# A change to a kernel

A Trainium2 kernel in Tile. Each change is traced through the code before it is run; then its result is given, and at the end why.

## The inputs

From the reference program:

~~~python
D_MODEL = 1024
BATCH = 1
SEQ = 512
DEPTH = 1
GRID_W = 64
CTX_LEN = 256
HEAD_DIM = 64
A_HEADS = 8
A_KV_HEADS = 2
A_GROUP = A_HEADS // A_KV_HEADS
A_WIDTH = A_HEADS * HEAD_DIM
B_HEADS = 4
B_V_DIM = 2 * HEAD_DIM
B_WIDTH = B_HEADS * B_V_DIM
N_BRANCH = 2
A_Q_COLS = A_HEADS * HEAD_DIM
A_KV_COLS = A_KV_HEADS * HEAD_DIM
B_QK_COLS = B_HEADS * 2 * HEAD_DIM
IN_SPLIT = [A_Q_COLS, A_KV_COLS, A_KV_COLS, B_QK_COLS, B_QK_COLS, B_WIDTH, D_MODEL, D_MODEL]
IN_COLS = sum(IN_SPLIT)
IN_OFFSETS = [int(v) for v in np.cumsum(IN_SPLIT)[:-1]]
ROPE_THETA = 10000.0
AXIS_PAIRS = HEAD_DIM // 4
Q_BLOCK = 128
N_EXPERTS = 32
TOP_K = 4
D_EXPERT = D_MODEL
SWIGLU_LIMIT = 7.0
SWIGLU_ALPHA = 1.702
MOE_BLOCK = 128
N_MOD = 6
EPS = 1e-6
SUBLN_EPS = 1e-5
kernel_name = "hybrid_gqa_diffattn_moe_dit_block"
~~~

The reference program's inputs, by name, type and shape:

~~~text
x: float32 [1, 512, 1024]
c: float32 [1, 1024]
ctx: float32 [1, 256, 1024]
c_ctx: float32 [1024]
w_ada: float32 [1, 1024, 6144]
b_ada: float32 [1, 6144]
norm_attn: float32 [1, 1024]
w_in: float32 [1, 1024, 4352]
q_norm_a: float32 [1, 64]
k_norm_a: float32 [1, 64]
q_norm_b: float32 [1, 64]
k_norm_b: float32 [1, 64]
lambda_q1: float32 [1, 64]
lambda_k1: float32 [1, 64]
lambda_q2: float32 [1, 64]
lambda_k2: float32 [1, 64]
subln_b: float32 [1, 128]
w_oa: float32 [1, 512, 1024]
w_ob: float32 [1, 512, 1024]
w_out: float32 [1, 1024, 1024]
norm_mlp: float32 [1, 1024]
router_w: float32 [1, 1024, 32]
router_b: float32 [1, 32]
w_gate: float32 [1, 32, 1024, 1024]
b_gate: float32 [1, 32, 1024]
w_up: float32 [1, 32, 1024, 1024]
b_up: float32 [1, 32, 1024]
w_down: float32 [1, 32, 1024, 1024]
b_down: float32 [1, 32, 1024]
~~~

## The kernel

This version passes the check below. Parts that the changes do not touch are left out, as marked.

~~~python
import math
from contextlib import ExitStack
import concourse.bass as bass
import concourse.tile as tile
from concourse import mybir
from concourse._compat import with_exitstack
FT = mybir.dt.float32
FR = mybir.dt.float32r
BF = mybir.dt.bfloat16
I32 = mybir.dt.int32
AF = mybir.ActivationFunctionType
OP = mybir.AluOpType
AX = mybir.AxisListType.X
PSUM = bass.MemoryType.PSUM
DRAM = bass.MemoryType.DRAM
T, TC, D, E = 512, 256, 1024, 32
NK = D // 128
HD = 64
EPS, SUBLN_EPS = 1e-6, 1e-5
LAM_INIT = 0.2
LIMIT, ALPHA = 7.0, 1.702
G_MAX = LIMIT / (1.0 + math.exp(-ALPHA * LIMIT))
QA, KA, VA, QB, KB, VB, GA, GB = 0, 512, 640, 768, 1280, 1792, 2304, 3328
# ... lines 24 to 29 left out
):
    nc = tc.nc
    PE, ACT, DVE, POOL, SP = nc.tensor, nc.scalar, nc.vector, nc.gpsimd, nc.sync
# ... lines 33 to 35 left out
    dram = ctx.enter_context(tc.tile_pool(name="dram", bufs=1, space=DRAM))
    h2d = dram.tile([T, D], FT, name="h2d")
    const = ctx.enter_context(tc.tile_pool(name="const", bufs=1))
    def open_pool(name, side=None, space=None, stack=None):
        s = stack if stack is not None else ctx
        kw = {}
        if side:
            kw["side"] = side
        if space:
            kw["space"] = space
        return s.enter_context(tc.tile_pool(name=name, bufs=1, **kw))
    def mm(o, l, r, start, stop):
        PE.matmul(o, l, r, start=start, stop=stop)
    def rep(ap, n):
        return ap[:, None, :].to_broadcast([ap.shape[0], n, ap.shape[1]])
    def col(ap, n):
        return ap[:, :, None].to_broadcast([ap.shape[0], ap.shape[1], n])
    marks = const.tile([128, 2, 128], FT, name="marks")
    SP.dma_start(marks, marks_in.rearrange("p (a q) -> p a q", a=2))
    ident = marks[:, 0]
    identr = const.tile([128, 128], FR, name="identr")
    DVE.tensor_copy(identr, ident)
    before = const.tile([128, 128], BF, name="before")
    DVE.tensor_copy(before, marks[:, 1])
    ones_b = const.tile([128, 128], BF, name="ones_b")
    DVE.memset(ones_b, 1.0)
    ones_f = const.tile([128, 128], FT, name="ones_f")
    DVE.memset(ones_f, 1.0)
    iota_e = const.tile([128, E], FT, name="iota_e")
    POOL.iota(iota_e, pattern=[[1, E]], base=0, channel_multiplier=0, allow_small_or_imprecise_dtypes=True)
    slots1 = const.tile([128, 128], FT, name="slots1")
    POOL.iota(slots1, pattern=[[1, 128]], base=1, channel_multiplier=0, allow_small_or_imprecise_dtypes=True)
    aux = const.tile([128, 4, 2, E], FT, name="aux")
    POOL.iota(aux[:, :, 0], pattern=[[128, 4], [0, E]], base=-T, channel_multiplier=1,
              allow_small_or_imprecise_dtypes=True)
    rkm = const.tile([128, 4, E], FT, name="rkm")
    Wov = const.tile([128, 4, E], FT, name="Wov")
    ones_e = const.tile([128, E], FT, name="ones_e")
    DVE.memset(ones_e, 1.0)
    cmax = const.tile([128, 1], I32, name="cmax")
    sil = const.tile([128, NK, 2], FT, name="sil")
# ... lines 77 to 79 left out
    wp = open_pool("wp", "left", stack=wst)
    acc = [gv.tile([128, D], FT, name=f"acc{j}") for j in range(2)]
    right = ExitStack()
    base = open_pool("base", "right", stack=right)
    gA = [base.tile([128, 4, T], FT, name=f"g{j}") for j in range(2)]
    yA = base.tile([128, 4, T], FT, name="y")
    rsq = base.tile([128, 4, 16], FT, name="rsq")
    gsub = base.tile([128, 1], FT, name="gsub")
    nlam = base.tile([128, 1], FT, name="nlam")
    cp = open_pool("cp", "right", stack=right)
    cTH = cp.tile([128, NK, TC], FR, name="cH")
    cTL = cp.tile([128, NK, TC], FR, name="cL")
    hst = ExitStack()
    hp = open_pool("hp", "right", stack=hst)
    hTH = hp.tile([128, NK, T], FR, name="hTH")
    hraw = [hp.tile([128, T], FT, name=f"l{k}") for k in range(NK)]
    rst = ExitStack()
    rop = open_pool("rop", "right", stack=rst)
    rope = rop.tile([128, 4, 2, 4, HD], FT, name="rope")
    gains = rop.tile([128, 4, HD], FT, name="gains")
    def load_raw(ap, a, b):
        raw = wp.tile([128, a, b], FT, name="wraw", bufs=3)
        SP.dma_start(raw, ap)
        return raw
    def split_w(raw, sub=None):
        a, b = raw.shape[1], raw.shape[2]
        h = wp.tile([128, a, b], FR, name="wh", bufs=4)
        l = wp.tile([128, a, b], FR, name="wl", bufs=4)
        ACT.copy(h, raw)
        (sub or DVE).tensor_sub(l, raw, h)
        return h, l
    def load_w(ap, a, b, sub=None):
        return split_w(load_raw(ap, a, b), sub)
    def rsqrt(pool, v, y, n, bufs=2):
        t = pool.tile([128, n], FT, name=f"rs_t{n}", bufs=bufs)
        DVE.tensor_scalar(y.bitcast(I32), v.bitcast(I32), 1, None, op0=OP.logical_shift_right)
        DVE.tensor_scalar(y.bitcast(I32), y.bitcast(I32), -1.0, float(0x5F3759DF), op0=OP.mult, op1=OP.add)
        for _ in range(3):
            DVE.scalar_tensor_tensor(t, y, -0.5, y, op0=OP.mult, op1=OP.mult)
            DVE.tensor_mul(t, t, v)
            DVE.scalar_tensor_tensor(y, t, 1.5, y, op0=OP.add, op1=OP.mult)
    start, pst = ExitStack(), ExitStack()
    sp = open_pool("sp", "left", stack=start)
    ps = open_pool("ps0", space=PSUM, stack=pst)
    cr = sp.tile([41, 128], FT, name="cr")
    SP.dma_start(cr, rows_in)
    chans = sp.tile([128, 8, HD], FT, name="h32", bufs=2)
    ACT.dma_start(chans, chans_in.to_broadcast([128, 8 * HD]).rearrange("p (j d) -> p j d", d=HD))
    rt = sp.tile([128, 2, 4, HD], FT, name="h32", bufs=2)
    ACT.dma_start(rt, rope_in.rearrange("p (a i d) -> p a i d", a=2, i=4))
    DVE.tensor_copy(gains, chans[:, 0:4])
    xin = sp.tile([128, 4, D], FT, name="xin")
    cin = sp.tile([128, 2, D], FT, name="cin")
    p_cols = ps.tile([128, 64], FT, name="pc", bufs=1)
    PE.transpose(p_cols[:, :41], cr, ident[:41, :41])
    cols = sp.tile([128, 41], FT, name="cols")
# ... lines 136 to 139 left out
    ACT.activation(s2, cc, AF.Tanh, scale=0.5)
    DVE.tensor_scalar(s2, s2, 0.5, 0.5, op0=OP.mult, op1=OP.add)
    DVE.tensor_mul(s2, s2, cc)
    sil4 = sp.tile([128, NK, 4], FT, name="sil4")
    DVE.memset(sil4, 0.0)
    silr = sp.tile([128, NK, 4], FR, name="silr")
# ... lines 146 to 149 left out
    ms = sp.tile([128, 8], FT, name="ms")
    rr = sp.tile([128, 8], FT, name="rr")
    def normalized(src, nt, o):
        v, r = ms[:, o:o + nt], rr[:, o:o + nt]
        junk = sp.tile([128, D], FT, name="junk", bufs=1)
        for i in range(nt):
            ACT.activation(junk, src[:, i], AF.Square, scale=1.0 / 32.0, accum_out=v[:, i:i + 1])
        DVE.tensor_scalar(v, v, EPS, None, op0=OP.add)
        rsqrt(sp, v, r, nt)
        for i in range(nt):
            DVE.tensor_scalar(src[:, i], src[:, i], r[:, i:i + 1], None, op0=OP.mult)
    le = sp.tile([128, 2], FT, name="le")
    lp = sp.tile([128, 2, HD], FT, name="lp")
    for a in range(2):
        DVE.tensor_mul(lp[:, a], chans[:, 4 + 2 * a], chans[:, 5 + 2 * a])
    DVE.reduce_sum(le, lp, axis=AX)
    ACT.activation(le, le, AF.Exp)
    DVE.tensor_sub(nlam, le[:, 1:2], le[:, 0:1])
    DVE.tensor_scalar(nlam, nlam, LAM_INIT, None, op0=OP.subtract)
# ... lines 169 to 175 left out
    def channels(ps, src, nt, k, dst, bufs):
        p = ps.tile([128, 4, 128], FT, name="ptr", bufs=bufs)
        for i in range(nt):
            PE.transpose(p[:, i], src[:, i, k * 128:(k + 1) * 128], ident)
        ACT.copy(dst, p[:, :nt].rearrange("p i t -> p (i t)"))
    p_mod = ps.tile([128, 4, 512], FT, name="pmod")
    p_mc = ps.tile([128, 16, 4], FT, name="pc", bufs=1)
    md = sp.tile([128, 16, 2], FT, name="md")
    def columns(hf):
        modr = sp.tile([4, 2, 512], FT, name="junk", bufs=1)
        for n in (2 * hf, 2 * hf + 1):
            (ACT.copy if n % 2 else DVE.tensor_copy)(modr[:, n % 2], p_mod[0:4, n])
            for j in range(4 * n, 4 * n + 4):
                PE.transpose(p_mc[:, j], modr[:, n % 2, (j % 4) * 128:(j % 4 + 1) * 128], ident[:4, :4])
        js = slice(8 * hf, 8 * hf + 8)
        pairs = p_mc[:, js].rearrange("p j (w a) -> p j w a", a=2)
        DVE.tensor_add(md[:, js], pairs[:, :, :, 0], col(cols[:, 24 + 8 * hf:32 + 8 * hf], 2))
        DVE.tensor_add(md[:, js], md[:, js], pairs[:, :, :, 1])
    for hf in range(2):
        for k in range(NK):
            w = w_ada[k * 128:(k + 1) * 128, hf * D:(hf + 1) * D].rearrange("p (o d) -> p o d", o=1)
            if k % 2:
                raw = sp.tile([128, 1, D], FT, name="araw", bufs=4)
# ... lines 199 to 217 left out
    def group_aps(c0, width):
        return [w_in[kc * 256:(kc + 1) * 256, c0:c0 + width].rearrange("(a p) c -> p a c", p=128) for kc in range(4)]
    def load_group(c0, width):
        return [load_w(ap, 2, width) for ap in group_aps(c0, width)]
# ... lines 222 to 225 left out
    Ac = sp.tile([128, NK, 2], FT, name="Ac")
    DVE.scalar_tensor_tensor(Ac, md[:, 8:16], 1.0, col(cols[:, 16:24], 2), op0=OP.add, op1=OP.mult)
    pst.close()
    def modulated(raw, k, w, H, L):
        n = raw.shape[1]
        h = sp.tile([128, 512], FT, name="h32", bufs=2)
        ACT.activation(H, raw, AF.Identity, bias=Bc[:, k, w:w + 1], scale=Ac[:, k, w:w + 1])
        POOL.tensor_scalar(h[:, :n], raw, Ac[:, k, w:w + 1], Bc[:, k, w:w + 1], op0=OP.mult, op1=OP.add)
        DVE.tensor_sub(L(), h[:, :n], H)
    hTL = []
    def low(k):
        hTL.append(hp.tile([128, T], FR, name=f"l{k}"))
        return hTL[k]
    def rows(i, k):
        if i < 4:
            return hTH[:, k, i * 128:(i + 1) * 128], hTL[k][:, i * 128:(i + 1) * 128]
        return cTH[:, k, (i - 4) * 128:(i - 3) * 128], cTL[:, k, (i - 4) * 128:(i - 3) * 128]
    def product3(p, h, l, wh, wl, first, last):
        mm(p, h, wh, first, False)
        mm(p, h, wl, False, False)
        mm(p, l, wh, False, last)
    def product3g(p, wh, wl, h, l, first, last):
        mm(p, wh, h, first, False)
        mm(p, wl, h, False, False)
        mm(p, wh, l, False, last)
    late = []
    def flush(n=0):
        while len(late) > n:
            late.pop(0)()
    def row_product(p, ws, width, i, ks):
        for k in ks:
            wh, wl = ws[k // 2][0][:, k % 2], ws[k // 2][1][:, k % 2]
            h, l = rows(i, k)
            product3(p[:, :width], h, l, wh, wl, k == 0, k == NK - 1)
    def project(ps, ws, width, tiles, done, lag=1, then=None):
        out = None
        for i in tiles:
            p = ps.tile([128, 512], FT, name="pp", bufs=6)
            row_product(p, ws, width, i, range(NK))
            if i == tiles[-1] and then:
                out = then()
            late.append(done(i, p))
            flush(lag)
        return out
    def qk_post(pp, p, nh, j, i, is_q, bufs=2):
        n = nh * HD
        src = p[:, :n]
        sq = pp.tile([128, 512], FT, name="sq", bufs=bufs)
        ACT.activation(sq[:, :n], src, AF.Square, scale=0.125)
        v = pp.tile([128, nh], FT, name=f"v{nh}", bufs=2)
        DVE.reduce_sum(v, sq[:, :n].rearrange("p (h d) -> p h d", d=HD), axis=AX)
        DVE.tensor_scalar(v, v, EPS, None, op0=OP.add)
        r = pp.tile([128, nh], FT, name=f"y{nh}", bufs=2)
        rsqrt(pp, v, r, nh)
        s3 = src.rearrange("p (h d) -> p h d", d=HD)
        o = pp.tile([128, 512], FT, name="qr", bufs=2)
# ... lines 282 to 292 left out
        S = rope[:, j, 1, i].rearrange("p (d two) -> p d two", two=2)
# ... lines 294 to 298 left out
    def split2(dst, src):
        ACT.copy(dst[:, :, 0], src)
        POOL.tensor_sub(dst[:, :, 1], src, dst[:, :, 0])
    def heads_transposed(ps, src, dst, i):
        for hh in range(2):
            pt = ps.tile([128, 4, 128], FR, name="ptr", bufs=2)
            for h in range(4):
                PE.transpose(pt[:, h], src[:, 4 * hh + h].rearrange("p a d -> p (a d)"), identr)
            ACT.copy(dst[:, 4 * hh:4 * hh + 4, i * 128:(i + 1) * 128], pt)
    pj = ExitStack()
    ps = open_pool("psA", space=PSUM, stack=pj)
    p_kva = [ps.tile([128, 512], FT, name="pp", bufs=6) for _ in range(6)]
    w_kva = []
    for kc in range(4):
# ... lines 313 to 317 left out
        if kc == 1:
            normalized(cin, 2, 4)
            craw = sp.tile([128, NK, TC], FT, name="xin")
# ... lines 321 to 329 left out
    QTA = [base.tile([128, 4, T], FR, name=f"g{2 + j}") for j in range(2)]
    KHA = ap_.tile([128, 2, T + TC], FR, name="KHA")
    KLA = ap_.tile([128, 2, T + TC], FR, name="KLA")
    VAs = ap_.tile([128, 6, 2, 128], FR, name="VAs")
    pp = open_pool("pp", "right", stack=pj)
    def qa_done(i, p):
        o = qk_post(pp, p, 8, 0, i, True)
        q2 = pp.tile([128, 8, 2, HD], FR, name="q2", bufs=2)
        split2(q2, o)
        def pe():
            for hh in range(2):
                pt = ps.tile([128, 4, 128], FR, name="ptr", bufs=2)
                for h in range(4):
                    PE.transpose(pt[:, h], q2[:, 4 * hh + h].rearrange("p a d -> p (a d)"), identr)
                ACT.copy(QTA[hh][:, :, i * 128:(i + 1) * 128], pt)
        return pe
    def kva_done(i, p):
# ... lines 347 to 351 left out
        k2 = pp.tile([128, 2, 2, 2, HD], FR, name="k2", bufs=4)
        ACT.copy(k2[:, 0], o4)
        POOL.tensor_sub(k2[:, 1], o4, k2[:, 0])
        def pe():
            pt = ps.tile([128, 2, 2, 128], FR, name="ptr", bufs=2)
            for hl in range(2):
                for h in range(2):
                    PE.transpose(pt[:, hl, h], k2[:, hl, h].rearrange("p a d -> p (a d)"), identr)
            ACT.copy(KHA[:, :, i * 128:(i + 1) * 128], pt[:, 0])
            ACT.copy(KLA[:, :, i * 128:(i + 1) * 128], pt[:, 1])
        return pe
    w_qa = load_group(QA, 512)
    for i in range(3):
        late.append(kva_done(i, p_kva[i]))
    for i in range(4):
        p = ps.tile([128, 512], FT, name="pp", bufs=6)
        row_product(p, w_qa, 512, i, range(NK))
        flush(max(3 - i, 1))
        if i < 3:
            late.append(kva_done(3 + i, p_kva[3 + i]))
        late.append(qa_done(i, p))
    at = ExitStack()
    def gate_raws(c0, m):
        return load_raw(w_in[:, c0 + m * 128:c0 + (m + 1) * 128].rearrange("(k p) c -> p k c", p=128), NK, 128)
    def gates(alloc, c0, dst, sub):
        nxt = split_w(gate_raws(c0, 0), sub)
        for m in range(NK):
            wh, wl = nxt
            p = alloc(m)
            for k in range(NK):
# ... lines 382 to 384 left out
                if k == NK - 1:
                    ACT.activation(dst[m // 4][:, m % 4], p, AF.Tanh, scale=0.5)
                if k % 2:
                    yield
    fill = gates(lambda m: ps.tile([128, T], FT, name="pp", bufs=6) if m == 0 else ps.tile([128, T], FT, name="pg", bufs=1),
                 GA, gA, POOL)
    for _ in range(3):
        next(fill)
    flush()
    next(fill)
    pj.close()
    tp = open_pool("tp", "right", stack=at)
    ps = open_pool("psB", space=PSUM, stack=at)
    def scores(ps, tp, q_of, kh, kl, rs, P, sm):
        S = ps.tile([128, 768], FT, name="S", bufs=2, padded_shape=[128, 1024])
        for n0, n1 in ((0, 512), (512, 768)):
            mm(S[:, n0:n1], q_of[0], kh[:, n0:n1], True, False)
            mm(S[:, n0:n1], q_of[1], kl[:, n0:n1], False, True)
        mx = tp.tile([128, 1], FT, name="mx", bufs=4)
        DVE.reduce_max(mx, S, axis=AX)
        nb = tp.tile([128, 1], FT, name="nb", bufs=4)
        DVE.tensor_scalar(nb, mx, rs, -1.0, op0=OP.mult, op1=OP.mult)
        ACT.activation(P, S, AF.Exp, bias=nb, scale=rs, accum_out=sm)
    def p_transposed(ps, Ps, kp):
        pt = ps.tile([128, 2, 256], FT, name="pt", bufs=2)
        for a in range(2):
            for qi in range(2):
                kt = 2 * kp + a
                PE.transpose(pt[:, a, qi * 128:(qi + 1) * 128], Ps[qi][:, kt * 128:(kt + 1) * 128], ident)
        return pt
    class UnitA:
        def __init__(self, qp, h):
            self.qp, self.h, self.kv, self.P, self.t = qp, h, h // 4, [], []
        def scores(self, qi):
            i, h = self.qp * 2 + qi, self.h
            P = tp.tile([128, 768], FT, name="P", bufs=6)
            sm = tp.tile([128, 1], FT, name="sm", bufs=4)
            qT = QTA[h // 4][:, h % 4, i * 128:(i + 1) * 128]
            scores(ps, tp, (qT, qT), KHA[:, self.kv], KLA[:, self.kv], rsq[:, i, h:h + 1], P, sm)
            r = tp.tile([128, 1], FT, name="r", bufs=4)
            DVE.reciprocal(r, sm)
            ACT.activation(P, P, AF.Copy, scale=r)
            self.P.append(P)
        def transpose(self, kp):
            pt = p_transposed(ps, self.P, kp)
            H = tp.tile([128, 2, 256], FR, name="ptH", bufs=3)
            L = tp.tile([128, 2, 256], FR, name="ptL", bufs=3)
            ACT.copy(H, pt)
            DVE.tensor_sub(L, pt, H)
            self.t.append((H, L))
        def values(self, kp):
            if kp == 0:
                self.yp = ps.tile([128, 256], FT, name="yp", bufs=1, padded_shape=[128, 512])
            H, L = self.t[kp]
            for a in range(2):
                kt = 2 * kp + a
                mm(self.yp, VAs[:, kt, self.kv], H[:, a], kt == 0, False)
                mm(self.yp, VAs[:, kt, self.kv], L[:, a], False, kt == 5)
        def end(self):
            tmp = tp.tile([64, 256], FT, name="ytmp", bufs=2)
            ACT.copy(tmp, self.yp[64:128])
            o = (self.h % 2) * 64
            DVE.tensor_add(yA[o:o + 64, self.h // 2, self.qp * 256:(self.qp + 1) * 256], self.yp[0:64], tmp)
# ... lines 448 to 469 left out
    a_stack.close()
    b_stack = ExitStack()
    bp = open_pool("bp", "left", stack=b_stack)
    KTB = bp.tile([128, 8, T + TC], FR, name="KTB")
    VBt = bp.tile([128, 6, 512], FT, name="VBt")
    pj = ExitStack()
    pp = open_pool("ppB", "right", stack=pj)
    ps = open_pool("psD", space=PSUM, stack=pj)
    def kb_done(i, p):
        o = qk_post(pp, p, 8, 3, i, False, 1)
        k2 = pp.tile([128, 8, 2, HD], FR, name="q2", bufs=2)
        split2(k2, o)
        return lambda: heads_transposed(ps, k2, KTB, i)
    def vb_done(i, p):
        ACT.copy(VBt[:, i], p)
        return lambda: None
    def qb_done(i, p):
        o = qk_post(pp, p, 8, 2, i, True, 1)
        POOL.tensor_copy(QBt[:, i], o.rearrange("p h d -> p (h d)"))
        return lambda: None
    w = project(ps, load_group(KB, 512), 512, range(6), kb_done, then=lambda: load_group(VB, 512))
    w = project(ps, w, 512, range(6), vb_done, then=lambda: load_group(QB, 512))
    QBt = cp.tile([128, 4, 512], FT, name="cH")
    project(ps, w, 512, range(4), qb_done)
    flush()
    gB = [base.tile([128, 4, T], FT, name=f"g{2 + j}") for j in range(2)]
    fill = gates(lambda m: ps.tile([128, T], FT, name="pp", bufs=6), GB, gB, DVE)
# ... lines 497 to 500 left out
    def ada_begin(a, j):
        POOL.memset(a, 0.0)
        SP.dma_start(a[0:1], b_ada[:, (2 + j) * D:(3 + j) * D])
    def ada_rest(a, j, k):
        raw = load_raw(w_ada[k * 128:(k + 1) * 128, (2 + j) * D:(3 + j) * D].rearrange("p (o d) -> p o d", o=1), 1, D)
        DVE.scalar_tensor_tensor(a, raw[:, 0], sil[:, k, 0:1], a, op0=OP.mult, op1=OP.add)
    def ada_end(ps, a, scale):
        for n in range(2):
            ns = slice(n * 512, (n + 1) * 512)
            p = ps.tile([128, 512], FT, name="po", bufs=2)
            mm(p, ones_f, a[:, ns], True, True)
            ACT.activation(a[:, ns], p, AF.Copy, scale=scale)
    ada_begin(acc[0], 0)
    ada_begin(acc[1], 1)
    g2 = ExitStack()
    ps = open_pool("psG", space=PSUM, stack=g2)
    for m in range(NK):
        ada_rest(acc[0], 0, m)
# ... lines 519 to 523 left out
    def out_raw(w, m2):
        return load_raw(w[:, m2 * 256:(m2 + 1) * 256].rearrange("(k p) c -> p k c", p=128), 4, 256)
    def out_products(alloc, w, yH, yL, done, sub):
        nxt = split_w(out_raw(w, 0), sub)
        for mi in range(NK):
# ... lines 529 to 532 left out
            for k in range(4):
# ... lines 534 to 538 left out
                yield
    ac = open_pool("ac", "right", stack=right)
    acc.append(ac.tile([128, D], FT, name="ac"))
    ada_begin(acc[2], 2)
    at = ExitStack()
    tp = open_pool("tpB", "right", stack=at)
    ps = open_pool("psE", space=PSUM, stack=at)
    yAH = tp.tile([128, 4, T], FR, name="yAH")
    yAL = tp.tile([128, 4, T], FR, name="yAL")
    s1 = tp.tile([128, 16], FT, name="s1")
    yv = ps.tile([128, 512], FT, name="yv", bufs=1)
    yp, pv = yv[:, 0:256], yv[:, 256:272]
    def queries(u):
        h, i0 = u.h, 2 * u.qp
        q4 = QBt[:, i0:i0 + 2, h * 128:(h + 1) * 128].rearrange("p i (m d) -> p m i d", m=2)
        qds = [tp.tile([128, 2, 2, 2, HD], FR, name=f"qd{hl}", bufs=1) for hl in range(2)]
        for m in range(2):
            q_dup = q4[:, m, :, None, :].to_broadcast([128, 2, 2, HD])
            ACT.copy(qds[0][:, m], q_dup)
            POOL.tensor_sub(qds[1][:, m], q_dup, qds[0][:, m])
        def pe():
            u.q = []
            for hl in range(2):
                QT = tp.tile([128, 2, 256], FR, name=f"qt{hl}", bufs=2)
                pq = ps.tile([128, 4, 128], FR, name="pt", bufs=2)
                for j in range(4):
                    PE.transpose(pq[:, j], qds[hl][:, j // 2, j % 2].rearrange("p a d -> p (a d)"), identr)
                ACT.copy(QT.rearrange("p m t -> p (m t)"), pq.rearrange("p i t -> p (i t)"))
                u.q.append(QT)
        return pe
    class UnitB:
        def __init__(self, h, qp):
            self.h, self.qp, self.P, self.t, self.pm = h, qp, [], [], []
        def scores(self, qi, m):
            i, h = self.qp * 2 + qi, self.h
            P = tp.tile([128, 768], FT, name="P", bufs=5)
            if m == 0:
                self.pm, self.sm = [], tp.tile([128, 1], FT, name="sm", bufs=4)
# ... lines 577 to 580 left out
            scores(ps, tp, (self.q[0][:, m, sl], self.q[1][:, m, sl]), kt, kt, rsq[:, i, rcol:rcol + 1], P,
                   self.sm if m else sums)
            self.pm.append(P)
            if m:
                r = tp.tile([128, 1], FT, name="r2", bufs=4)
                DVE.reciprocal(r, self.sm)
                DVE.scalar_tensor_tensor(r, sums, nlam, r, op0=OP.mult, op1=OP.mult)
                DVE.scalar_tensor_tensor(self.pm[0], P, r, self.pm[0], op0=OP.mult, op1=OP.add)
                self.P.append(self.pm[0])
        def transpose(self, kp):
            pt = p_transposed(ps, self.P, kp)
            F = tp.tile([128, 2, 256], FT, name="ptF", bufs=3)
            ACT.copy(F, pt)
            self.t.append(F)
        def values(self, kp):
            for a in range(2):
                kt = 2 * kp + a
                mm(yp, VBt[:, kt, self.h * 128:(self.h + 1) * 128], self.t[kp][:, a], kt == 0, kt == 5)
        def end(self):
            h, qp = self.h, self.qp
            if qp == 0:
                yBt[h] = tp.tile([128, T], FT, name="yB", bufs=1)
            ACT.copy(yBt[h][:, qp * 256:(qp + 1) * 256], yp)
            sq = tp.tile([128, 256], FT, name="sqB", bufs=1)
            ACT.activation(sq, yp, AF.Square)
            def pe():
                for qi in range(2):
                    i = qp * 2 + qi
                    mm(pv[:, 4 * h + i:4 * h + i + 1], sq[:, qi * 128:(qi + 1) * 128], ones_f[:, 0:1], True, True)
                if qp:
                    subln(h)
            late.append(pe)
    yBt = {}
    def subln(h):
        hs = slice(4 * h, 4 * h + 4)
        v = tp.tile([128, 4], FT, name="v4", bufs=2)
        t = tp.tile([128, 4], FT, name="t4", bufs=2)
        DVE.scalar_tensor_tensor(v, s1[:, hs], SUBLN_EPS, s1[:, hs], op0=OP.mult, op1=OP.mult)
        DVE.scalar_tensor_tensor(v, pv[:, hs], 1.0 / 128.0, v, op0=OP.mult, op1=OP.add)
        rsqrt(tp, v, t, 4)
        def pe():
            p = ps.tile([128, T], FT, name="pt", bufs=2)
            for i in range(4):
                mm(p[:, i * 128:(i + 1) * 128], t[:, i:i + 1].to_broadcast([128, 128]), ident, True, True)
            y = yBt[h]
            DVE.scalar_tensor_tensor(y, y, gsub, p, op0=OP.mult, op1=OP.mult)
            ACT.copy(yBH[:, h], y)
            DVE.tensor_sub(yBL[:, h], y, yBH[:, h])
        late.append(pe)
    def merge_a(m, p):
        g = gA[m // 4][:, m % 4]
        DVE.scalar_tensor_tensor(g, g, 1.0, p, op0=OP.add, op1=OP.mult)
    units = [UnitB(h, qp) for h in range(4) for qp in range(2)]
    q_first = queries(units[0])
    for k in range(4):
        ACT.copy(yAH[:, k], yA[:, k])
        POOL.tensor_sub(yAL[:, k], yA[:, k], yAH[:, k])
    fill = out_products(lambda m: ps.tile([128, T], FT, name="pg", bufs=1), w_oa, yAH, yAL, merge_a, POOL)
    q_first()
    yBH = cp.tile([128, 4, T], FR, name="cL")
    yBL = base.tile([128, 4, T], FR, name="y")
# ... lines 642 to 677 left out
    def merge_b(m, p):
        a, b = gA[m // 4][:, m % 4], gB[m // 4][:, m % 4]
        DVE.scalar_tensor_tensor(b, b, 1.0, p, op0=OP.add, op1=OP.mult)
        DVE.tensor_add(b, b, a)
        if m % 4 == 3:
            j = m // 4
            h = base.tile([128, 4, T], FR, name=f"g{j}")
            l = base.tile([128, 4, T], FR, name="g2") if j else cp.tile([128, 4, T], FR, name="cH")
            for k in range(4):
                ACT.copy(h[:, k], gB[j][:, k])
                DVE.tensor_sub(l[:, k], gB[j][:, k], h[:, k])
            mTH.append(h)
            mTL.append(l)
    for _ in out_products(lambda m: ps.tile([128, 768], FT, name="S", bufs=2, padded_shape=[128, 1024])[:, :T],
                          w_ob, yBH, yBL, merge_b, DVE):
        pass
    at.close()
    b_stack.close()
    f1 = ExitStack()
    rp = open_pool("rp", "right", stack=right)
    fp = open_pool("fp", "right", stack=f1)
    ps = open_pool("psH", space=PSUM, stack=f1)
    x1 = fp.tile([128, 4, D], FT, name="x1")
    gm_bc = rp.tile([128, 2, D], FT, name="raw1")[:, 0]
    for i in range(4):
        POOL.dma_start(x1[:, i], x2[i * 128:(i + 1) * 128])
    ga_bc, sh_bc, sc_bc = acc
    nm = fp.tile([128, D], FT, name="nm")
    POOL.dma_start(nm, norm_mlp.to_broadcast([128, D]))
    rw = fp.tile([128, NK, E], FT, name="rw")
    POOL.dma_start(rw, router_w[0].rearrange("(k p) e -> p k e", p=128))
    rb = fp.tile([128, E], FT, name="rb")
    POOL.dma_start(rb, router_b.to_broadcast([128, E]))
    ada_begin(gm_bc, 3)
    bias = rp.tile([64, 3, D], FR, name="bias")
    sel = rp.tile([64, E], FR, name="sel")
    DVE.tensor_copy(sel[0:32], identr[0:32, 0:32])
    DVE.tensor_copy(sel[32:64], identr[32:64, 32:64])
    def expert_bias(j, b):
        braw = fp.tile([32, D], FT, name="braw")
        POOL.dma_start(braw, b[0])
        if j == 1:
            DVE.tensor_scalar(braw, braw, 1.0, None, op0=OP.add)
        ACT.copy(bias[0:32, j], braw)
        DVE.tensor_sub(bias[32:64, j], braw, bias[0:32, j])
    def routed(i):
        xi = x1[:, i]
        ms = fp.tile([128, 1], FT, name="ms2", bufs=2)
        r = fp.tile([128, 1], FT, name="r1", bufs=2)
        h2 = fp.tile([128, D], FT, name="h2", bufs=2)
        ACT.activation(h2, xi, AF.Square, scale=1.0 / 32.0, accum_out=ms)
        DVE.tensor_scalar(ms, ms, EPS, None, op0=OP.add)
        rsqrt(fp, ms, r, 1)
        DVE.scalar_tensor_tensor(h2, xi, r, sc_bc, op0=OP.mult, op1=OP.mult)
        DVE.tensor_add(h2, h2, sh_bc)
        POOL.dma_start(h2d[i * 128:(i + 1) * 128], h2)
        POOL.dma_start(out2[i * 128:(i + 1) * 128], xi)
        lg = fp.tile([128, E], FT, name="lg", bufs=2)
        mk = fp.tile([128, E], FT, name="mk", bufs=2)
        m8 = fp.tile([128, 8], FT, name="m8", bufs=2)
        hT = fp.tile([128, NK, 128], FT, name="hT", bufs=2)
        def transposes():
            pt = ps.tile([128, NK, 128], FT, name="pt", bufs=1)
            for k in range(NK):
                PE.transpose(pt[:, k], h2[:, k * 128:(k + 1) * 128], ident)
            ACT.copy(hT, pt)
        def logits():
            pl = ps.tile([128, E], FT, name="pl", bufs=2)
            for k in range(NK):
                mm(pl, hT[:, k], rw[:, k], k == 0, k == NK - 1)
            DVE.tensor_add(lg, pl, rb)
            DVE.max(m8, lg)
            gt = fp.tile([128, E], FT, name="gt", bufs=2)
            eq = fp.tile([128, E], FT, name="eq", bufs=2)
            need = fp.tile([128, 1], FT, name="need", bufs=2)
            DVE.tensor_scalar(gt, lg, m8[:, 3:4], None, op0=OP.is_gt)
            DVE.tensor_scalar(eq, lg, m8[:, 3:4], None, op0=OP.is_equal)
            DVE.reduce_sum(need, gt, axis=AX)
            DVE.tensor_scalar(need, need, -1.0, 4.0, op0=OP.mult, op1=OP.add)
            sc = fp.tile([128, E], FT, name="scn", bufs=2)
            DVE.tensor_tensor_scan(sc, ones_e, eq, 0.0, op0=OP.mult, op1=OP.add)
            DVE.scalar_tensor_tensor(eq, sc, need, eq, op0=OP.is_le, op1=OP.mult)
            mkb = const.tile([128, E], BF, name="mkb", bufs=4)
            DVE.tensor_add(mkb, gt, eq)
            masks.append(mkb)
            DVE.tensor_add(mk, gt, eq)
        def ranks():
            pr = ps.tile([128, E], FT, name="pl", bufs=2)
            mm(pr, before, masks[i], True, i == 0)
            for j in range(i):
                mm(pr, ones_b, masks[j], False, j == i - 1)
            nv = fp.tile([128, 1], FT, name="nv", bufs=2)
            DVE.tensor_scalar(nv, m8[:, 0:1], -1.0, None, op0=OP.mult)
            ex = fp.tile([128, E], FT, name="ex", bufs=2)
            ACT.activation(ex, lg, AF.Exp, bias=nv)
            DVE.tensor_mul(ex, ex, mk)
            sm = fp.tile([128, 1], FT, name="sme", bufs=2)
            DVE.reduce_sum(sm, ex, axis=AX)
            DVE.reciprocal(sm, sm)
            W = aux[:, i, 1]
            DVE.tensor_scalar(W, ex, sm, None, op0=OP.mult)
            DVE.scalar_tensor_tensor(rkm[:, i], pr, 1.0, mk, op0=OP.add, op1=OP.mult)
            DVE.scalar_tensor_tensor(Wov[:, i], rkm[:, i], 128.5, W, op0=OP.is_gt, op1=OP.mult)
        return transposes, logits, ranks
    def out_group(n):
        return [load_w(w_out[kc * 256:(kc + 1) * 256, n * 512:(n + 1) * 512].rearrange("(a p) c -> p a c", p=128), 2, 512)
                for kc in range(4)]
    masks, stages = [], []
    ws = out_group(0)
    for n in range(2):
        ns = slice(n * 512, (n + 1) * 512)
        for i in range(4):
            p = ps.tile([128, 512], FT, name="po", bufs=2)
            for k in range(NK):
                wh, wl = ws[k // 2][0][:, k % 2], ws[k // 2][1][:, k % 2]
                h, l = (t[k // 4][:, k % 4, i * 128:(i + 1) * 128] for t in (mTH, mTL))
                product3(p, h, l, wh, wl, k == 0, k == NK - 1)
            if n == 0 and i == 0:
                ada_end(ps, acc[0], 0.5)
                ada_end(ps, acc[1], 1.0)
                ada_end(ps, acc[2], 1.0)
                DVE.scalar_tensor_tensor(sc_bc, sc_bc, 1.0, nm, op0=OP.add, op1=OP.mult)
            if n == 0 and i == 3:
                ws = out_group(1)
            t = fp.tile([128, 512], FT, name="xt", bufs=2)
            DVE.tensor_mul(t, p, ga_bc[:, ns])
            DVE.tensor_add(x1[:, i, ns], x1[:, i, ns], t)
            if n:
                stages.append(routed(i))
                for back, s in ((1, 0), (2, 1), (2, 2)):
                    if i >= back:
# ... lines 809 to 812 left out
                if i:
                    expert_bias(i - 1, (b_gate, b_up, b_down)[i - 1])
    wst.close()
    ex = ExitStack()
    xp = open_pool("xp", "left", stack=ex)
    order = []
    for e in range(E):
# ... lines 820 to 828 left out
    def ahead(n):
        while len(ready) < n and at_block[0] < len(order):
            w, e, cs = order[at_block[0]]
            pool, tag = places[at_block[0] % len(places)]
            raw = pool.tile([128, 2, D], FT, name=tag)
            SP.dma_start(raw, w[e, cs * 256:(cs + 1) * 256].rearrange("(a p) f -> p a f", p=128))
            wh = xp.tile([128, 2, D], FR, name="wh", bufs=4)
            ACT.copy(wh, raw)
            wl = xp.tile([128, 2, D], FR, name="wl", bufs=3)
            DVE.tensor_sub(wl, raw, wh)
            ready.append((wh, wl))
            at_block[0] += 1
    stages[3][0]()
    stages[2][1]()
    stages[2][2]()
    stages[3][1]()
    stages[3][2]()
    ada_end(ps, gm_bc, 1.0)
    ahead(2)
    gm_last = gv.tile([128, D], FT, name="acc0")
    ACT.copy(gm_last, gm_bc)
    gm_bc = gm_last
    f1.close()
    ep = open_pool("ep", "right", stack=ex)
    ps = open_pool("psM", space=PSUM, stack=ex)
    def product(p, H, L):
        for cs in range(4):
            ahead(1)
            wh, wl = ready.pop(0)
            for a in range(2):
                k = 2 * cs + a
                for lhs, rhs in ((H, wh), (L, wh), (H, wl)):
                    for n in range(2):
                        ns = slice(n * 512, (n + 1) * 512)
                        mm(p[:, ns], lhs[:, k], rhs[:, a, ns], False, k == NK - 1 and rhs is wl)
            ahead(2)
    def transposed(src):
        pt = ps.tile([128, NK, 128], FT, name="pt", bufs=1)
        for k in range(NK):
            PE.transpose(pt[:, k], src[:, k * 128:(k + 1) * 128], ident)
        H = ep.tile([128, NK, 128], FR, name="tH", bufs=3)
        L = ep.tile([128, NK, 128], FR, name="tL", bufs=3)
        ACT.copy(H, pt)
        DVE.tensor_sub(L, pt, H)
        return H, L
    def placed(e):
        pi = ps.tile([128, NK, 128], FT, name="pt", bufs=1)[:, 0, 0:2]
        for i in range(4):
            oh = ep.tile([128, 128], FT, name="oh", bufs=2)
            POOL.tensor_scalar(oh, slots1, rkm[:, i, e:e + 1], None, op0=OP.is_equal)
            mm(pi, oh, aux[:, i, :, e], i == 0, i == 3)
        ix = ep.tile([128, 1], I32, name="ix", bufs=4)
        w = ep.tile([128, 1], FT, name="wsl", bufs=4)
        DVE.tensor_scalar(ix, pi[:, 0:1], float(T), None, op0=OP.add)
        DVE.tensor_copy(w, pi[:, 1:2])
        return ix, w
    def gathered(e):
        place[e] = placed(e)
        POOL.indirect_dma_start(
            out=xg[e % 2], out_offset=None, in_=h2d,
            in_offset=bass.IndirectOffsetOnAxis(ap=place[e][0][:, 0:1], axis=0), bounds_check=T - 1, oob_is_err=False)
    def biased(p, e, j):
        for n in range(2):
            ns = slice(n * 512, (n + 1) * 512)
            mm(p[:, ns], sel[:, e:e + 1].to_broadcast([64, 128]), bias[:, j, ns], True, False)
    def down(e, act):
        H, L = act
        py = ps.tile([128, D], FT, name="py", bufs=1)
        biased(py, e, 2)
        product(py, H, L)
        y = ep.tile([128, D], FT, name="ya", bufs=2)
        DVE.scalar_tensor_tensor(y, py, place[e][1], gm_bc, op0=OP.mult, op1=OP.mult)
        POOL.indirect_dma_start(
            out=out2, out_offset=bass.IndirectOffsetOnAxis(ap=place[e][0][:, 0:1], axis=0),
            in_=y, in_offset=None, bounds_check=T - 1, oob_is_err=False, compute_op=OP.add)
    place, xg = {}, []
    for b in range(2):
        t = ep.tile([128, D], FT, name=f"xg{b}")
        POOL.memset(t, 0.0)
        xg.append(t)
    gathered(0)
    XT = transposed(xg[0])
    prev = None
    for e in range(E):
        H, L = XT
        pg = ps.tile([128, D], FT, name="pg", bufs=1)
        biased(pg, e, 0)
        product(pg, H, L)
        if e + 1 < E:
            gathered(e + 1)
        g = ep.tile([128, D], FT, name="g", bufs=1)
        ACT.activation(g, pg, AF.Gelu_apprx_sigmoid)
        if prev is not None:
            down(e - 1, prev)
        if e + 1 < E:
            XT = transposed(xg[(e + 1) % 2])
        pu = ps.tile([128, D], FT, name="pu", bufs=1)
        biased(pu, e, 1)
        product(pu, H, L)
        u = ep.tile([128, D], FT, name="u", bufs=1)
        DVE.tensor_scalar(u, pu, LIMIT + 1.0, 1.0 - LIMIT, op0=OP.min, op1=OP.max)
        DVE.scalar_tensor_tensor(u, g, G_MAX, u, op0=OP.min, op1=OP.mult)
        prev = transposed(u)
        if e == 0:
            pr = ps.tile([128, NK, 128], FT, name="pt", bufs=1)[:, 0, 0:E]
            for j in range(4):
                mm(pr, ones_b, masks[j], j == 0, j == 3)
            cm = ep.tile([128, 1], FT, name="cm")
            DVE.reduce_max(cm, pr, axis=AX)
            DVE.tensor_copy(cmax, cm)
    down(E - 1, prev)
    ex.close()
    right.close()
    count = nc.values_load(cmax[0:1, 0:1], min_val=0, max_val=T)
    with tc.If(count > 128):
        vs = ExitStack()
        vp = open_pool("vp", stack=vs)
        ps = open_pool("psI", space=PSUM, stack=vs)
        xT = vp.tile([128, NK, T], FT, name="xT")
        acc = vp.tile([128, 4, D], FT, name="accv")
        POOL.memset(acc, 0.0)
        now = vp.tile([128, 1], FT, name="now")
        DVE.memset(now, 0.0)
        for i in range(4):
            t = vp.tile([128, D], FT, name="vt", bufs=2)
            SP.dma_start(t, h2d[i * 128:(i + 1) * 128])
            p = ps.tile([128, NK, 128], FT, name="vpt")
            for k in range(NK):
                PE.transpose(p[:, k], t[:, k * 128:(k + 1) * 128], ident)
            ACT.copy(xT[:, :, i * 128:(i + 1) * 128], p)
        with tc.For_i(0, E, 1) as e:
            gw = vp.tile([128, NK, D], FT, name="gw")
            uw = vp.tile([128, NK, D], FT, name="uw")
            dw = vp.tile([128, NK, D], FT, name="dw")
            for wt, w in ((gw, w_gate), (uw, w_up), (dw, w_down)):
                SP.dma_start(wt, w[bass.ds(e, 1)].rearrange("o (k p) f -> p (o k) f", p=128))
            gb = vp.tile([128, 3, D], FT, name="gb")
            for j, b in enumerate((b_gate, b_up, b_down)):
                SP.dma_start(gb[:, j], b[0][bass.ds(e, 1)].to_broadcast([128, D]))
            m = vp.tile([128, E], FT, name="vm")
            DVE.tensor_scalar(m, iota_e, now, None, op0=OP.is_equal)
            DVE.tensor_scalar(now, now, 1.0, None, op0=OP.add)
            for i in range(4):
                wc = vp.tile([128, 1], FT, name="wc", bufs=2)
                wm = vp.tile([128, E], FT, name="wm", bufs=2)
                DVE.tensor_mul(wm, m, Wov[:, i])
                DVE.reduce_sum(wc, wm, axis=AX)
                gu = []
                for j, wt in enumerate((gw, uw)):
                    p = ps.tile([128, D], FT, name=f"vp{j}")
                    for n in range(2):
                        ns = slice(n * 512, (n + 1) * 512)
                        for k in range(NK):
                            mm(p[:, ns], xT[:, k, i * 128:(i + 1) * 128], wt[:, k, ns], k == 0, k == NK - 1)
                    t = vp.tile([128, D], FT, name=f"vg{j}")
                    DVE.tensor_add(t, p, gb[:, j])
                    gu.append(t)
                g, u = gu
                DVE.tensor_scalar(g, g, LIMIT, None, op0=OP.min)
                s = vp.tile([128, D], FT, name="vs")
                ACT.activation(s, g, AF.Sigmoid, scale=ALPHA)
                DVE.tensor_mul(g, g, s)
                DVE.tensor_scalar(u, u, LIMIT, -LIMIT, op0=OP.min, op1=OP.max)
                DVE.scalar_tensor_tensor(u, u, 1.0, g, op0=OP.add, op1=OP.mult)
                p = ps.tile([128, NK, 128], FT, name="vpt")
                for k in range(NK):
                    PE.transpose(p[:, k], u[:, k * 128:(k + 1) * 128], ident)
                aT = vp.tile([128, NK, 128], FT, name="aT")
                ACT.copy(aT, p)
                p = ps.tile([128, D], FT, name="vp0")
                for n in range(2):
                    ns = slice(n * 512, (n + 1) * 512)
                    for k in range(NK):
                        mm(p[:, ns], aT[:, k], dw[:, k, ns], k == 0, k == NK - 1)
                DVE.tensor_add(u, p, gb[:, 2])
                DVE.scalar_tensor_tensor(acc[:, i], u, wc, acc[:, i], op0=OP.mult, op1=OP.add)
        for i in range(4):
            DVE.tensor_mul(acc[:, i], acc[:, i], gm_bc)
            POOL.dma_start(out2[i * 128:(i + 1) * 128], acc[:, i], accum_op=OP.add)
        vs.close()
    gst.close()
_INS = ["x", "c", "ctx", "c_ctx", "w_ada", "b_ada", "norm_attn", "w_in", "q_norm_a", "k_norm_a", "q_norm_b",
        "k_norm_b", "lambda_q1", "lambda_k1", "lambda_q2", "lambda_k2", "subln_b", "w_oa", "w_ob", "w_out",
        "norm_mlp", "router_w", "router_b", "w_gate", "b_gate", "w_up", "b_up", "w_down", "b_down"]
_OUTS = [((1, 512, 1024), "float32")]
def _rope_tables():
    import numpy as np
    rows, gw, pairs = 512 // 64, 64, 16
    row = np.repeat(np.arange(rows, dtype=np.float32), gw)
    colm = np.tile(np.arange(gw, dtype=np.float32), rows)
    inv = (np.float32(1.0) / np.float32(10000.0) ** (np.arange(pairs, dtype=np.float32) / np.float32(pairs))).astype(np.float32)
    ang = np.concatenate([row[:, None] * inv, colm[:, None] * inv], axis=-1).astype(np.float32)
    c, s = np.cos(ang), np.sin(ang)
    t = np.stack([np.repeat(c, 2, axis=1), np.stack([-s, s], axis=-1).reshape(rows * gw, 64)])
    return np.ascontiguousarray(t.reshape(2, 4, 128, 64).transpose(2, 0, 1, 3).reshape(128, 512), np.float32)
def kernel(**inputs):
    import numpy as _np
# ... lines 1026 to 1028 left out
    from concourse.bass_utils import run_bass_kernel_spmd as _run
    nc = _bacc.Bacc("TRN2", target_bir_lowering=False, num_devices=1)
    arrays, args = {}, []
    feed = [(n, _np.ascontiguousarray(inputs[n])) for n in _INS]
    flat = {n: _np.reshape(inputs[n], -1) for n in _INS if inputs[n].size <= 6144}
    feed += [
# ... lines 1035 to 1038 left out
        ("rope", _rope_tables()),
        ("marks", _np.concatenate([_np.eye(128), _np.triu(_np.ones((128, 128)), 1)], axis=1).astype(_np.float32)),
    ]
    for name, a in feed:
        arrays[f"in_{name}_dram"] = a
        args.append(nc.dram_tensor(f"in_{name}_dram", a.shape, _mybir.dt.from_np(a.dtype), kind="ExternalInput").ap())
    for i, (shape, dtype) in enumerate(_OUTS):
        dt = _mybir.dt.from_np(_np.dtype(dtype))
        args.append(nc.dram_tensor(f"out_{i}_dram", shape, dt, kind="ExternalOutput").ap())
# ... lines 1048 to 1050 left out
    got = tuple(r.results[0][f"out_{i}_dram"] for i in range(len(_OUTS)))
    return got[0]
~~~

## The check

Each version is built for the chip and then run in the instruction-level simulator with its race detector on. The run must end, and the outputs must be finite and agree with the reference within bounds. A version can fail by a data race, a semaphore race, a deadlock, NaN or inf, wrong values, a read of memory that it has not written, or a refusal by the build. The simulator fills memory that was never written with NaN and refuses most reads of bytes that still belong to an earlier tile. Tile gives a tile its slot at its first write; tiles of one tag take their slots in the order in which the code first writes them, while other ready work may be reordered; a deadlock over slots is found when the kernel is built. The race detector takes semaphore waits and drains, with what follows from them, as order. Queue order serves between TensorE's matmuls and transposes, except in the row-tile case below; on another engine it does not order a compute instruction's write after an earlier compute instruction's read, whatever the distance. It also counts as data races, when nothing orders them, two engines on one PSUM bank and 32-partition quadrant, reads included; two matmuls from different row tiles of one tiling mode into one bank and quadrant; and two Pool instructions in which different Q7 cores both read or both write the same 16 partitions, the cores being counted from each operand's start partition. A wait on an engine's compute instruction covers its earlier compute instructions. Most reads of SBUF or PSUM bytes last written under another tensor's name are refused, padding included.

## Change 1, to the kernel above

~~~diff
--- before.py
+++ after.py
@@ -507,7 +507,7 @@
     def ada_end(ps, a, scale):
         for n in range(2):
             ns = slice(n * 512, (n + 1) * 512)
-            p = ps.tile([128, 512], FT, name="po", bufs=2)
+            p = ps.tile([128, D], FT, name=("pg", "pu")[n], bufs=1)[:, ns]
             mm(p, ones_f, a[:, ns], True, True)
             ACT.activation(a[:, ns], p, AF.Copy, scale=scale)
     ada_begin(acc[0], 0)
@@ -693,10 +693,10 @@
         pass
     at.close()
     b_stack.close()
-    f1 = ExitStack()
+    ex, f1 = ExitStack(), ExitStack()
     rp = open_pool("rp", "right", stack=right)
     fp = open_pool("fp", "right", stack=f1)
-    ps = open_pool("psH", space=PSUM, stack=f1)
+    ps = open_pool("psM", space=PSUM, stack=ex)
     x1 = fp.tile([128, 4, D], FT, name="x1")
     gm_bc = rp.tile([128, 2, D], FT, name="raw1")[:, 0]
     for i in range(4):
@@ -714,7 +714,7 @@
     DVE.tensor_copy(sel[0:32], identr[0:32, 0:32])
     DVE.tensor_copy(sel[32:64], identr[32:64, 32:64])
     def expert_bias(j, b):
-        braw = fp.tile([32, D], FT, name="braw")
+        braw = fp.tile([32, D], FT, name="hT", bufs=1)
         POOL.dma_start(braw, b[0])
         if j == 1:
             DVE.tensor_scalar(braw, braw, 1.0, None, op0=OP.add)
@@ -725,8 +725,7 @@
         ms = fp.tile([128, 1], FT, name="ms2", bufs=2)
         r = fp.tile([128, 1], FT, name="r1", bufs=2)
         h2 = fp.tile([128, D], FT, name="h2", bufs=2)
-        ACT.activation(h2, xi, AF.Square, scale=1.0 / 32.0, accum_out=ms)
-        DVE.tensor_scalar(ms, ms, EPS, None, op0=OP.add)
+        DVE.scalar_tensor_tensor(ms, sqs[:, i, 0:1], EPS, sqs[:, i, 1:2], op0=OP.add, op1=OP.add)
         rsqrt(fp, ms, r, 1)
         DVE.scalar_tensor_tensor(h2, xi, r, sc_bc, op0=OP.mult, op1=OP.mult)
         DVE.tensor_add(h2, h2, sh_bc)
@@ -735,14 +734,15 @@
         lg = fp.tile([128, E], FT, name="lg", bufs=2)
         mk = fp.tile([128, E], FT, name="mk", bufs=2)
         m8 = fp.tile([128, 8], FT, name="m8", bufs=2)
-        hT = fp.tile([128, NK, 128], FT, name="hT", bufs=2)
+        hT = fp.tile([128, NK, 128], FT, name="hT", bufs=1)
         def transposes():
             pt = ps.tile([128, NK, 128], FT, name="pt", bufs=1)
             for k in range(NK):
                 PE.transpose(pt[:, k], h2[:, k * 128:(k + 1) * 128], ident)
             ACT.copy(hT, pt)
         def logits():
-            pl = ps.tile([128, E], FT, name="pl", bufs=2)
+            py = ps.tile([128, D], FT, name="py", bufs=1)
+            pl = py[:, 0:E]
             for k in range(NK):
                 mm(pl, hT[:, k], rw[:, k], k == 0, k == NK - 1)
             DVE.tensor_add(lg, pl, rb)
@@ -762,7 +762,7 @@
             masks.append(mkb)
             DVE.tensor_add(mk, gt, eq)
         def ranks():
-            pr = ps.tile([128, E], FT, name="pl", bufs=2)
+            pr = ps.tile([128, D], FT, name="py", bufs=1)[:, 512:512 + E]
             mm(pr, before, masks[i], True, i == 0)
             for j in range(i):
                 mm(pr, ones_b, masks[j], False, j == i - 1)
@@ -783,11 +783,12 @@
         return [load_w(w_out[kc * 256:(kc + 1) * 256, n * 512:(n + 1) * 512].rearrange("(a p) c -> p a c", p=128), 2, 512)
                 for kc in range(4)]
     masks, stages = [], []
+    sqs = fp.tile([128, 4, 2], FT, name="sqs")
     ws = out_group(0)
     for n in range(2):
         ns = slice(n * 512, (n + 1) * 512)
         for i in range(4):
-            p = ps.tile([128, 512], FT, name="po", bufs=2)
+            p = ps.tile([128, D], FT, name=("pg", "pu")[i % 2], bufs=1)[:, ns]
             for k in range(NK):
                 wh, wl = ws[k // 2][0][:, k % 2], ws[k // 2][1][:, k % 2]
                 h, l = (t[k // 4][:, k % 4, i * 128:(i + 1) * 128] for t in (mTH, mTL))
@@ -802,6 +803,7 @@
             t = fp.tile([128, 512], FT, name="xt", bufs=2)
             DVE.tensor_mul(t, p, ga_bc[:, ns])
             DVE.tensor_add(x1[:, i, ns], x1[:, i, ns], t)
+            ACT.activation(t, x1[:, i, ns], AF.Square, scale=1.0 / 32.0, accum_out=sqs[:, i, n:n + 1])
             if n:
                 stages.append(routed(i))
                 for back, s in ((1, 0), (2, 1), (2, 2)):
@@ -813,7 +815,6 @@
                 if i:
                     expert_bias(i - 1, (b_gate, b_up, b_down)[i - 1])
     wst.close()
-    ex = ExitStack()
     xp = open_pool("xp", "left", stack=ex)
     order = []
     for e in range(E):
@@ -838,11 +839,33 @@
             DVE.tensor_sub(wl, raw, wh)
             ready.append((wh, wl))
             at_block[0] += 1
+    place, xg = {}, []
+    for b in range(2):
+        t = xp.tile([128, D], FT, name=f"xg{b}")
+        POOL.memset(t, 0.0)
+        xg.append(t)
     stages[3][0]()
     stages[2][1]()
     stages[2][2]()
     stages[3][1]()
     stages[3][2]()
+    def placed(e):
+        pi = ps.tile([128, NK, 128], FT, name="pt", bufs=1)[:, 0, 0:2]
+        for i in range(4):
+            oh = xp.tile([128, 128], FT, name="oh", bufs=2)
+            POOL.tensor_scalar(oh, slots1, rkm[:, i, e:e + 1], None, op0=OP.is_equal)
+            mm(pi, oh, aux[:, i, :, e], i == 0, i == 3)
+        ix = xp.tile([128, 1], I32, name="ix", bufs=4)
+        w = xp.tile([128, 1], FT, name="wsl", bufs=4)
+        DVE.tensor_scalar(ix, pi[:, 0:1], float(T), None, op0=OP.add)
+        DVE.tensor_copy(w, pi[:, 1:2])
+        return ix, w
+    def gathered(e):
+        place[e] = placed(e)
+        POOL.indirect_dma_start(
+            out=xg[e % 2], out_offset=None, in_=h2d,
+            in_offset=bass.IndirectOffsetOnAxis(ap=place[e][0][:, 0:1], axis=0), bounds_check=T - 1, oob_is_err=False)
+    gathered(0)
     ada_end(ps, gm_bc, 1.0)
     ahead(2)
     gm_last = gv.tile([128, D], FT, name="acc0")
@@ -850,7 +873,6 @@
     gm_bc = gm_last
     f1.close()
     ep = open_pool("ep", "right", stack=ex)
-    ps = open_pool("psM", space=PSUM, stack=ex)
     def product(p, H, L):
         for cs in range(4):
             ahead(1)
@@ -871,22 +893,6 @@
         ACT.copy(H, pt)
         DVE.tensor_sub(L, pt, H)
         return H, L
-    def placed(e):
-        pi = ps.tile([128, NK, 128], FT, name="pt", bufs=1)[:, 0, 0:2]
-        for i in range(4):
-            oh = ep.tile([128, 128], FT, name="oh", bufs=2)
-            POOL.tensor_scalar(oh, slots1, rkm[:, i, e:e + 1], None, op0=OP.is_equal)
-            mm(pi, oh, aux[:, i, :, e], i == 0, i == 3)
-        ix = ep.tile([128, 1], I32, name="ix", bufs=4)
-        w = ep.tile([128, 1], FT, name="wsl", bufs=4)
-        DVE.tensor_scalar(ix, pi[:, 0:1], float(T), None, op0=OP.add)
-        DVE.tensor_copy(w, pi[:, 1:2])
-        return ix, w
-    def gathered(e):
-        place[e] = placed(e)
-        POOL.indirect_dma_start(
-            out=xg[e % 2], out_offset=None, in_=h2d,
-            in_offset=bass.IndirectOffsetOnAxis(ap=place[e][0][:, 0:1], axis=0), bounds_check=T - 1, oob_is_err=False)
     def biased(p, e, j):
         for n in range(2):
             ns = slice(n * 512, (n + 1) * 512)
@@ -901,12 +907,6 @@
         POOL.indirect_dma_start(
             out=out2, out_offset=bass.IndirectOffsetOnAxis(ap=place[e][0][:, 0:1], axis=0),
             in_=y, in_offset=None, bounds_check=T - 1, oob_is_err=False, compute_op=OP.add)
-    place, xg = {}, []
-    for b in range(2):
-        t = ep.tile([128, D], FT, name=f"xg{b}")
-        POOL.memset(t, 0.0)
-        xg.append(t)
-    gathered(0)
     XT = transposed(xg[0])
     prev = None
     for e in range(E):
~~~

### Trace

1. Hunks in order.
- `ada_end`: `p` moves from tag `po` (bufs=2, one bank) to a half of a two-bank tile, tag `pg` for n=0 and `pu` for n=1, bufs=1.
- `psH` on `f1` becomes `psM` on `ex`, opened earlier; `ex` is created earlier.
- `braw` takes tag `hT`; `hT` drops to bufs=1.
- `routed`: the mean square comes from `sqs` by one DVE instruction instead of an ACT Square plus an add.
- `logits` and `ranks`: tag `pl` (bufs=2) becomes tag `py` (bufs=1), columns 0:32 and 512:544.
- Output projection: `po` becomes `pg`/`pu` by `i % 2`, half `ns`.
- New ACT Square with `accum_out=sqs[:, i, n:n + 1]`.
- `xg`, `oh`, `ix`, `wsl` move from `ep` to `xp`; `placed`, `gathered` and `gathered(0)` move ahead of `ada_end(ps, gm_bc, 1.0)`.

2. PSUM size. The tags of `psM` are `pg`, `pu`, `py`, `pt`. Each is [128, 1024] fp32, 4 KiB per partition, two 2 KiB banks. Four tags at bufs=1 make 16 KiB, eight banks, which is the whole of PSUM as the Trainium skill's PSUM page gives it. `at.close()` closes `psE` before. It fits provided that `g2` was closed in lines not printed, and `psE` followed it in the passing code. Each matmul output (512 or fewer columns inside one half) stays in one bank.

3. `braw` and `hT` on one slot. First writes in code order: with n=0, i=1, 2 and 3 write `braw0`, `braw1` and `braw2`, each read only inside `expert_bias`; with n=1, i=1 writes `hT0` (`ACT.copy(hT, pt)`), i=2 writes `hT1`, i=3 writes `hT2`; then `hT3` in `stages[3][0]()`. This assumes that the left-out lines 809 to 812 call `stages[i - back][s]`, as the printed `(1, 0), (2, 1), (2, 2)` suggests. The question is whether `hT1`, which precedes `logits(0)` in the code but needs `hT0` free, closes a circle.
`hT0` is freed by `mm(pl, hT[:, k], rw[:, k], ...)` of i=2. That needs `hT0`, `rw` and the `py` slot, none of which needs `hT1`. The transposes of stage 1 ahead of it on the PE need `pt`, freed by `ACT.copy(hT0)`, and `h2(1)`, made at i=1. So the matmuls run, then `hT1`. For `hT2` the same holds through `logits(1)`, whose `py` was freed by the reads of `ranks(0)`. For `hT3` it holds through `stages[2][1]()`. No circle here. Both tiles are 4096 bytes per partition.

4. `py` in `logits` and `ranks`. Each call makes a fresh tile. `pl` of `logits(0)` is read last by `DVE.tensor_add(lg, pl, rb)`, and `pr` by the `rkm` instruction; neither needs a later `py`. The later `py` of `down` comes after all of them. This closes.

5. `sqs`. Column n of row i is written by the new ACT instruction, for n=0 in the first pass and n=1 just before `routed(i)`. `DVE.scalar_tensor_tensor(ms, sqs[:, i, 0:1], EPS, sqs[:, i, 1:2], ...)` reads both after that. The scale 1/32 squared is 1/1024, so the two half sums add up to the mean over 1024. The junk output goes to `t`, whose last reader is the add into `x1`; Tile supplies that wait. Operands are SBUF, start partition 0. Values are sound.

6. The `pg`/`pu` tags in the projection, first trip, n=0, i=0. The lines are:
`p = ps.tile([128, D], FT, name=("pg", "pu")[i % 2], bufs=1)[:, ns]`, so `p` is a tile of tag `pg`, call it G0. The eight `product3` calls write G0[:, 0:512], so G0 takes the only `pg` slot at the first matmul.
Then, in the same trip, `if n == 0 and i == 0:` calls `ada_end(ps, acc[0], 0.5)`. `ps` is the same `psM`. Its n=0 makes another tile of tag `pg`, call it G1, first written by `mm(p, ones_f, a[:, ns], True, True)`. That matmul needs the slot that G0 holds.

7. Who frees G0? The `p` of `ada_end` is local, so the loop's `p` is still G0. Its last reader stands after the `if`: `DVE.tensor_mul(t, p, ga_bc[:, ns])` with ns = 0:512. The question is whether this read can run ahead of `ada_end`. `ga_bc, sh_bc, sc_bc = acc` makes `ga_bc` the tile `acc[0]`, the very `a` of the first `ada_end`. `ACT.activation(a[:, ns], p, AF.Copy, scale=scale)` writes `acc[0][:, 0:512]` from G1 before the read in code order. So the read of G0 waits for that write.

8. The chain with the names filled in:
- G1's matmul waits for the release of G0;
- G0's release waits for `tensor_mul(t, G0, acc[0][:, 0:512])`;
- that multiply waits for `activation(acc[0][:, 0:512], G1)`;
- that activation waits for G1's matmul.
Reordering cannot break it: each link is a data dependency or the one slot, and tiles of one tag take the slot in the order of first writes, G0 before G1. Before the change, `po` had bufs=2, G0 sat in one slot and the `ada_end` tiles passed through the other, so the circle did not exist. The n=1 half of `ada_end` uses `pu`, which is free at that time, but writes columns 512:1024 only and does not produce the columns that the multiply reads.

9. Could G0's position dodge it, for instance with the first write of G0 coming after `ada_end`? The `product3` loop stands before the `if`, so G0 is first written first. The circle stands on every schedule.

10. Remaining places. Later trips: (0,1) uses `pu`, (0,2) uses `pg`, each freed by a multiply that needs no further `pg` tile. `ada_end(ps, gm_bc, 1.0)` at the end finds both tags free. `gathered(0)` reads `h2d` after `routed(3)` wrote it, and needs `rkm` and `aux[:, i, 1]` from all four `ranks`, the last being `stages[3][2]()`; it stands after them. `xg` is memset before the gather. The `xp` tiles are left-side; the total there cannot be formed, as parts are left out.

11. Weighing. One fault is found, certain on every schedule: the single `pg` slot is asked for by `ada_end` while the projection tile that holds it waits for what `ada_end` computes. The space total of `xp` cannot be judged and gives no evidence against that. The forecast is a deadlock over slots, which should be reported when the kernel is built, at the first projection trip.

Verdict before the run: it deadlocks (chance of passing: 3 in 100).

### Result

The version deadlocked.

~~~text
DeadlockException: Deadlock detected!
Tile raw0_5968 (needed by I-5969, InstDMACopy from kernel.py::835) is waiting for a slot of tag 'raw0' (without tag= or offset=, a tile's tag is its name) of pool 'rp' (bufs=1); all of that tag's slots are held by raw0_5758.
Tile g0_5858 (needed by I-5859, InstDMACopy from kernel.py::835) is waiting for a slot of tag 'g0' (without tag= or offset=, a tile's tag is its name) of pool 'base' (bufs=1); all of that tag's slots are held by g0_4981.
Tile raw1_5840 (needed by I-5841, InstDMACopy from kernel.py::835) is waiting for a slot of tag 'raw1' (without tag= or offset=, a tile's tag is its name) of pool 'rp' (bufs=1); all of that tag's slots are held by raw1_5080.
Tile cH_5932 (needed by I-5933, InstDMACopy from kernel.py::835) is waiting for a slot of tag 'cH' (without tag= or offset=, a tile's tag is its name) of pool 'cp' (bufs=1); all of that tag's slots are held by cH_4982.
Tile pg_5147 (needed by I-5148, InstMatmult from kernel.py::48) is waiting for a slot of tag 'pg' (without tag= or offset=, a tile's tag is its name) of pool 'psM' (bufs=1); all of that tag's slots are held by pg_5122.
Tile wh_5282 (needed by I-5284, InstTensorCopy from kernel.py::108) is waiting for a slot of tag 'wh' (without tag= or offset=, a tile's tag is its name) of pool 'wp' (bufs=4); all of that tag's slots are held by wh_5100, wh_5106, wh_5112, wh_5118.
Tile wraw_5298 (needed by I-5299, InstDMACopy from kernel.py::102) is waiting for a slot of tag 'wraw' (without tag= or offset=, a tile's tag is its name) of pool 'wp' (bufs=3); all of that tag's slots are held by wraw_5280, wraw_5286, wraw_5292.
Tile pu_5255 (needed by I-5256, InstMatmult from kernel.py::48) is waiting for a slot of tag 'pu' (without tag= or offset=, a tile's tag is its name) of pool 'psM' (bufs=1); all of that tag's slots are held by pu_5176.
[cut]
~~~

## Trying a fix

Steps 6 to 8 found it. `pg_5147`, needed by matmul I-5148 at line 48, is `ada_end`'s n=0 tile; `pg_5122` is the projection's first tile, holding the sole `pg` slot. `ada_end` needs another tag: `py` is idle at both printed call sites. The list is cut.

~~~diff
--- before.py
+++ after.py
@@ -508,5 +508,5 @@
         for n in range(2):
             ns = slice(n * 512, (n + 1) * 512)
-            p = ps.tile([128, D], FT, name=("pg", "pu")[n], bufs=1)[:, ns]
+            p = ps.tile([128, D], FT, name=("py", "pu")[n], bufs=1)[:, ns]
             mm(p, ones_f, a[:, ns], True, True)
             ACT.activation(a[:, ns], p, AF.Copy, scale=scale)
~~~

The three first-trip `ada_end` calls cycle through `py` and `pu`, each freed by its own copy, so `acc[0]` becomes ready and the multiply frees `pg`. `logits` takes `py` later, and the last `ada_end` follows `ranks(3)`. PSUM stays at four tags, eight banks. The risk is SBUF: `xp` gains about 9 KiB beside `fp`, which loses 8 KiB through `braw` and `hT`; the full total cannot be formed. A fault hidden by the deadlock is possible but none is found. Chance of passing: 82 in 100.

The patched version passed the check.

The build ended and the check passed, which confirms that with `py` in place of `pg` in `ada_end` no slot circle is left and that the pools fit. The patched version was not run on a chip. The patch cures the fault and keeps the rest of the change; its cost is that `ada_end` now shares the one `py` slot with `logits`, `ranks` and `down`. No other place needs mending. The remaining hunks were tested together, so none is proven alone.

## Why change 1 failed

The rule, from the code and the message: a tile of which any use needs the result of a later tile of the same tag cannot share one slot with it. The earlier kernel had `po` with bufs=2, so the projection tile kept one slot and `ada_end` went through the other. The other waits listed are likely backlog behind this stall.

On a chip. The build stops while the instructions are being ordered, so no program exists and nothing reaches a chip.

The trace in hindsight. Steps 6 to 9 decided it, and they hold: the one `pg` slot, the alias `ga_bc` = `acc[0]`, and first writes in code order.

Step 2 rested on an unprinted close of `g2`, and step 3 guessed that the left-out lines call `stages[i - back][s]`. The left-side total of step 10 stayed open. The patched version keeps psM's four tags, the `hT`/`braw` sharing and the `xp` tiles, so its pass shows that they fit and close no circle; it does not show what the left-out lines say. No second fault appeared.

To carry over. When a change moves a helper's scratch tile onto a one-slot tag, check at each call whether the caller holds a tile of that tag, and whether any pending use of that tile needs what the helper computes, aliases included.
